# A change to a kernel

A Trainium2 kernel in raw Bass. Each change is traced through the code before it is run; then its result is given, and at the end why.

## The inputs

From the reference program:

~~~python
D_MODEL = 1024
BATCH = 1
SEQ = 1024
DEPTH = 1
GLA_HEADS = 4
GLA_DK = 64
GLA_DV = 128
GLA_RANK = 16
GLA_GATE_TEMP = 16.0
GLA_CHUNK = 64
GLA_WIDTH = GLA_HEADS * GLA_DV
DIFF_HEADS = 4
DIFF_DH = 64
DIFF_DV = 2 * DIFF_DH
DIFF_WIDTH = DIFF_HEADS * DIFF_DV
Q_BLOCK = 128
MIX_WIDTH = GLA_WIDTH + DIFF_WIDTH
REL_BUCKETS = 32
REL_MAX_DIST = 128
D_FF = 2816
CONV_WIDTH = 3
N_MOD = 6
EPS = 1e-6
IN_SIZES = (
    GLA_HEADS * GLA_DK,
    GLA_HEADS * GLA_DK,
    GLA_WIDTH,
    GLA_WIDTH,
    GLA_RANK,
    GLA_RANK,
    DIFF_HEADS * 2 * DIFF_DH,
    DIFF_HEADS * 2 * DIFF_DH,
    DIFF_WIDTH,
)
IN_TOTAL = sum(IN_SIZES)
_first_inputs = first_inputs
_narrow_inputs = first_inputs
DEPTH_2 = 2
GRID_W = 64
CTX_LEN = 256
MIX_WIDTH_2 = D_MODEL
S5_WIDTH = (3 * MIX_WIDTH_2) // 4
FNET_WIDTH = MIX_WIDTH_2 - S5_WIDTH
S5_H = 16
S5_GROUPS = S5_WIDTH // S5_H
S5_P = 64
FNET_GROUPS = 4
FNET_GW = FNET_WIDTH // FNET_GROUPS
POOL_WIDTH = MIX_WIDTH_2 // 2
CONV_K = 3
def setup_inputs(seed=0):
    out = dict(first_inputs(seed))
    for name, value in second_inputs(seed + 1).items():
        if name != "x":
            out[name + "_2"] = value
    return out
def setup_inputs(seed=0):
    import zlib
    import numpy as np
    out = dict(_drawn_inputs(seed))
    spreads = {}
    factors = {'diff_lambda_q1': 30.656,
     'diff_lambda_q2': 8.0,
     'ctx_2': 64.0,
     'c_ctx_2': 64.0,
     'norm_g_2': 8.0,
     'ada_b_2': 3.869,
     's5_lam_re_2': 64.0,
     's5_lam_im_2': 37.728,
     's5_log_step_2': 58.92,
     's5_b_re_2': 49.072,
     's5_b_im_2': 43.24,
     's5_c_re_2': 53.624,
     's5_c_im_2': 50.536,
     's5_d_2': 7.824,
     's5_glu_w_2': 2.905,
     's5_glu_b_2': 42.532,
     'pool_scale_2': 41.186,
     'final_g_2': 8.005}
    for name, (base, spread) in spreads.items():
        noise = np.random.default_rng([zlib.crc32(name.encode()), seed]).standard_normal(out[name].shape)
        drawn = base * np.exp(spread * noise) if base else spread * noise
        out[name] = __import__('jax').numpy.asarray(drawn.astype(out[name].dtype))
    for name, factor in factors.items():
        out[name] = (out[name] * factor).astype(out[name].dtype)
    return out
~~~

## The kernel

This version passes the check below. Parts that the changes do not touch are left out, as marked.

~~~python
import numpy as np
import concourse.bass as bass
from concourse import mybir
from contextlib import ExitStack
F32 = mybir.dt.float32
F32R = mybir.dt.float32r
ACT = mybir.ActivationFunctionType
ALU = mybir.AluOpType
P = 128
D = 1024
L = 1024
KD = D // P
LC = 256
# ... lines 14 to 16 left out
HEADS = 4
DK = 64
CHUNK = 64
NCHUNK = L // CHUNK
TT = L // P
# ... lines 22 to 24 left out
LINE = 2 * L
# ... lines 26 to 29 left out
GROUPS = 48
# ... lines 31 to 45 left out
VEC = {}
_at = 0
for _name, _n in VEC_SIZES:
    VEC[_name] = _at
# ... lines 50 to 53 left out
CONST = {}
_at = 0
for _name, _n in CONST_SIZES:
    CONST[_name] = _at
    _at += _n
NCONST = _at
SH_A, SC_A, G_A, SH_F, SC_F, G_F = (8 * i for i in range(6))
SH_0, SC_0, G_0, SH_1, SC_1, G_1 = (48 + 8 * i for i in range(6))
N_ADA = 96
def in_pairs(engine, n, body, after_first=lambda: None):
# ... lines 64 to 73 left out
class Streams:
    def __init__(self, nc, ctx):
        self.staged = [ctx.enter_context(nc.sbuf_tensor(f"w_staged{s}", [P, D], F32)) for s in range(2)]
        self.hi = [ctx.enter_context(nc.sbuf_tensor(f"w_hi{s}", [P, D], F32R)) for s in range(2)]
        self.lo = [ctx.enter_context(nc.sbuf_tensor(f"w_lo{s}", [P, D], F32R)) for s in range(2)]
        self.loaded = [ctx.enter_context(nc.semaphore(f"w_loaded{s}")) for s in range(2)]
# ... lines 80 to 86 left out
def project(nc, st, name, weights, n, kb, rhs_hi, rhs_lo, tokens, evacuator, evacuate, store=None, before=()):
# ... lines 88 to 91 left out
    with ExitStack() as ctx:
        ps = [ctx.enter_context(nc.psum_tensor(f"ps_{name}{s}", [P, banks * BANK], F32)) for s in range(2)]
        block = ctx.enter_context(nc.Block())
# ... lines 95 to 112 left out
        def take_out(engine, i, s, turn, first):
            engine.wait_ge(st.done, base + i + 1)
            if store is not None and not first:
                engine.wait_ge(store.stored[s], turn * 16)
# ... lines 117 to 130 left out
        def _(pool):
            def low(i, s, turn, first):
                pool.wait_ge(st.hi_ready, base + i + 1)
                nc.gpsimd.tensor_tensor(st.lo[s][:, 0:width], st.staged[s][:, 0:width],
                                        st.hi[s][:, 0:width].bitcast(F32), ALU.subtract).then_inc(st.split, 1)
            in_pairs(pool, n, low, lambda: [b.gpsimd(pool) for b in before])
        @block.vector
        def _(dve):
            for b in before:
                b.vector(dve)
            if evacuator == "vector":
                in_pairs(dve, n, lambda i, s, turn, first: take_out(dve, i, s, turn, first))
# ... lines 143 to 162 left out
class Store:
    def __init__(self, nc, ctx, name, tokens, to):
        self.places = [ctx.enter_context(nc.sbuf_tensor(f"{name}_place{s}", [P, tokens], F32)) for s in range(2)]
        self.stored = [ctx.enter_context(nc.semaphore(f"{name}_stored{s}")) for s in range(2)]
        self.to = to
class Norms:
    def __init__(self, nc, ctx):
        self.gained = ctx.enter_context(nc.semaphore("norm_gained"))
        self.squared = ctx.enter_context(nc.semaphore("norm_squared"))
# ... lines 172 to 176 left out
        self.scaled = ctx.enter_context(nc.semaphore("norm_scaled"))
# ... lines 178 to 187 left out
    def sync(self, sp):
        pass
    def scalar(self, act):
        pass
    def vector(self, dve):
        pass
    def gpsimd(self, pool):
        pass
    def tensor(self, pe):
        pass
class InverseRms(Part):
    def __init__(self, nc, g, nm, ctx, name, x, kb, tokens, rstd=None, psum=None, squares=None):
        self.nc, self.g, self.nm, self.x, self.kb = nc, g, nm, x, kb
# ... lines 201 to 205 left out
        self.rstd = self.acc[:, :] if rstd is None else rstd
        self.cols = ctx.enter_context(nc.sbuf_tensor(f"rms_cols_{name}", [P, tokens // P], F32))
        if psum is None:
            psum = ctx.enter_context(nc.psum_tensor(f"ps_{name}", [P, -(-tokens // BANK) * BANK], F32))
# ... lines 210 to 214 left out
    def scalar(self, act):
        nc, nm = self.nc, self.nm
        def square(k, s, turn, first):
            if not first:
                act.wait_ge(nm.added, self.strips0 + k - 1)
            nc.scalar.activation(self.sq[s][:, :], strip(self.x, k), ACT.Square).then_inc(nm.squared, 1)
        in_pairs(act, self.kb, square)
        act.wait_ge(nm.inverted, 2 * self.n0 + 1)
        nc.scalar.activation(self.cols[:, :], self.cols[:, :], ACT.Sqrt).then_inc(nm.rooted, 1)
    def vector(self, dve):
        nc, nm = self.nc, self.nm
# ... lines 226 to 234 left out
        nc.vector.tensor_scalar(self.cols[:, :], self.ps[:, 0:self.tiles], 1.0 / (self.kb * P), EPS,
                                ALU.mult, ALU.add).then_inc(nm.inverted, 1)
        dve.wait_ge(nm.rooted, self.n0 + 1)
        nc.vector.reciprocal(self.cols[:, :], self.cols[:, :]).then_inc(nm.inverted, 1)
        dve.wait_ge(nm.spread, self.n0 + 1)
        nc.vector.tensor_copy(self.rstd, self.ps[:, 0:self.tiles * P]).then_inc(nm.scaled, 1)
        dve.wait_ge(nm.scaled, self.scaled0 + 1)
    def tensor(self, pe):
        nc, nm = self.nc, self.nm
# ... lines 244 to 249 left out
        for j in range(self.tiles):
            last = nc.tensor.matmul(self.ps[:, j * P:(j + 1) * P], self.cols[:, j:j + 1].to_broadcast([P, P]),
                                    self.g.consts[:, CONST["ident"]:CONST["ident"] + P], start=True, stop=True)
        last.then_inc(nm.spread, 1)
class NormaliseSplit(InverseRms):
    def __init__(self, nc, g, nm, ctx, name, x, kb, tokens, weight, scale, shift, hi, lo, psum=None, squares=None):
        super().__init__(nc, g, nm, ctx, name, x, kb, tokens, None, psum, squares)
        self.gain = ctx.enter_context(nc.sbuf_tensor(f"gain_{name}", [P, kb], F32))
        self.weight, self.scale, self.shift, self.hi, self.lo = weight, scale, shift, hi, lo
        self.split0, self.gain0 = nm.n_split, nm.n_gains
        nm.n_split += kb
        nm.n_gains += 1
        nm.n_scaled += 2 * kb
    def vector(self, dve):
        nc, nm, t = self.nc, self.nm, self.sq
# ... lines 265 to 268 left out
        def scale(k, s, turn, first):
            if not first:
                dve.wait_ge(nm.split, self.split0 + k - 1)
            nc.vector.tensor_tensor(t[s][:, :], strip(self.x, k), self.rstd, ALU.mult).then_inc(nm.scaled, 1)
            dve.wait_ge(nm.scaled, scaled0 + k * 2 + 1)
            nc.vector.tensor_scalar(t[s][:, :], t[s][:, :], self.gain[:, bass.ds(k, 1)], self.shift[:, bass.ds(k, 1)],
                                    ALU.mult, ALU.add).then_inc(nm.scaled, 1)
        in_pairs(dve, self.kb, scale)
    def scalar(self, act):
        super().scalar(act)
        scaled0 = self.scaled0 + 1
        def high(k, s, turn, first):
            act.wait_ge(self.nm.scaled, scaled0 + k * 2 + 2)
            self.nc.scalar.copy(strip(self.hi, k), self.sq[s][:, :]).then_inc(self.nm.hi_ready, 1)
        in_pairs(act, self.kb, high)
    def gpsimd(self, pool):
        def low(k, s, turn, first):
            pool.wait_ge(self.nm.hi_ready, self.split0 + k + 1)
            self.nc.gpsimd.tensor_tensor(strip(self.lo, k), self.sq[s][:, :], strip(self.hi, k).bitcast(F32),
                                         ALU.subtract).then_inc(self.nm.split, 1)
        in_pairs(pool, self.kb, low)
class SplitParts(Part):
    def __init__(self, nc, nm, x, kb, hi, lo):
        self.nc, self.nm, self.x, self.kb, self.hi, self.lo = nc, nm, x, kb, hi, lo
        self.split0 = nm.n_split
        nm.n_split += kb
    def scalar(self, act):
        def high(k, s, turn, first):
            self.nc.scalar.copy(strip(self.hi, k), strip(self.x, k)).then_inc(self.nm.hi_ready, 1)
        in_pairs(act, self.kb, high)
    def gpsimd(self, pool):
        def low(k, s, turn, first):
            pool.wait_ge(self.nm.hi_ready, self.split0 + k + 1)
            self.nc.gpsimd.tensor_tensor(strip(self.lo, k), strip(self.x, k), strip(self.hi, k).bitcast(F32),
                                         ALU.subtract).then_inc(self.nm.split, 1)
        in_pairs(pool, self.kb, low)
class LoadStrips(Part):
    def __init__(self, x, dram, loaded):
        self.x, self.dram, self.loaded = x, dram, loaded
    def sync(self, sp):
        sp.dma_start(self.x, self.dram.rearrange("(k p) t -> p k t", p=P)).then_inc(self.loaded, 16)
    def vector(self, dve):
        dve.wait_ge(self.loaded, 16)
class SpillStrips(Part):
    def __init__(self, x, dram, norm, spilled):
        self.x, self.dram, self.norm, self.spilled = x, dram, norm, spilled
# ... lines 315 to 327 stand in the diff
    BEFORE = PIECES - BATCHES
    HALF = KD // 2 * BANK
    with ExitStack() as ctx:
        consts_loaded = ctx.enter_context(nc.semaphore("consts_loaded"))
        silu_ready = ctx.enter_context(nc.semaphore("ada_silu_ready"))
        w_loaded = [ctx.enter_context(nc.semaphore(f"ada_loaded{s}")) for s in range(4)]
        half_done = ctx.enter_context(nc.semaphore("ada_half_done"))
# ... lines 335 to 342 left out
        ps_mod = ctx.enter_context(nc.psum_tensor("ps_mod", [P, BANK], F32))
        mod = ps_mod[:, 0:3 * N_ADA].rearrange("p (n c) -> p n c", c=3)
# ... lines 345 to 349 left out
        block = ctx.enter_context(nc.Block())
        @block.sync
        def _(sp):
            sp.dma_start(g.vecs[:, :], g.dram["vecs"]).then_inc(consts_loaded, 16)
            sp.dma_start(g.consts[:, :], g.dram["consts"]).then_inc(consts_loaded, 16)
# ... lines 355 to 362 left out
            sp.dma_start(x_in, g.dram["x"].rearrange("(k p) t -> p k t", p=P)).then_inc(x_loaded, 16)
            sp.wait_ge(x_loaded, 16)
        @block.scalar
        def _(act):
# ... lines 367 to 369 left out
            for j, name in enumerate(("c", "c2", "cctx")):
                last = nc.scalar.activation(cond[:, :, j], g.vecs[:, VEC[name]:VEC[name] + KD], ACT.Silu)
# ... lines 372 to 383 left out
        def _(pool):
            mat_pool(pool)
        @block.tensor
        def _(pe):
            line_pe(pe, ps[0])
            pe.wait_ge(silu_ready, 1)
            def turn_row(i, s):
                pe.wait_ge(row_ready, i + 1)
                for q in range(BANK // P):
                    last = nc.tensor.matmul(mod[:, bass.ds(i * (BANK // P) + q, 1), :].rearrange("p a c -> p (a c)"),
                                            row[s][:, q * P:(q + 1) * P], g.consts[0:3, CONST["ident"]:CONST["ident"] + 3],
# ... lines 395 to 434 left out
        block = ctx.enter_context(nc.Block())
        @block.sync
        def _(sp):
            def load(i, s, turn, first):
                if not first:
                    sp.wait_ge(st.split, base + i - 1)
                sp.dma_start(st.staged[s][:, :], g.dram["w_v"][bass.ds(i, 1), :, :].rearrange("a p n -> p (a n)")
                             ).then_inc(st.loaded[s], 16)
            in_pairs(sp, n, load)
# ... lines 444 to 460 left out
        def _(pool):
            def low(i, s, turn, first):
                pool.wait_ge(st.hi_ready, base + i + 1)
                nc.gpsimd.tensor_tensor(st.lo[s][:, :], st.staged[s][:, :], st.hi[s][:, :].bitcast(F32),
                                        ALU.subtract).then_inc(st.split, 1)
            in_pairs(pool, n, low)
# ... lines 467 to 491 left out
        def _(dve):
            for i in range(n):
                dve.wait_ge(turned, i + 1)
                nc.vector.tensor_copy(vtok[:, :, i, :], ps_t[i % 2][:, :, :]).then_inc(stored, 1)
# ... lines 496 to 516 left out
        block = ctx.enter_context(nc.Block())
        @block.sync
        def _(sp):
            for d in range(2):
                sp.dma_start(dec_w[32 * d:32 * d + 16, :], g.dram["dec_w"][d]).then_inc(dec_loaded, 16)
            bias_image(g, sp, image_stored)
# ... lines 523 to 597 left out
        block = ctx.enter_context(nc.Block())
# ... lines 599 to 636 left out
        block = ctx.enter_context(nc.Block())
# ... lines 638 to 669 left out
        def _(dve):
            for n, h, t in steps:
                dve.wait_ge(scored, n + 1)
                if n >= 2:
                    dve.wait_ge(done, n - 1)
                nc.vector.tensor_tensor(att[n % 2][:, :, :], ps_a[n % 2][:, :, :], masks, ALU.mult).then_inc(masked, 1)
        @block.scalar
        def _(act):
            for n, h, t in steps:
                act.wait_ge(done, n + 1)
                nc.scalar.copy(out[:, h, t * P:(t + 1) * P], ps_o[n % 2][:, 0:P]).then_inc(taken, 1)
def head_norms(nc, g, name, o, weight, factor, gate, out):
    with ExitStack() as ctx:
        sq = ctx.enter_context(nc.sbuf_tensor(f"hsq_{name}", [P, HEADS, L], F32))
        cols = ctx.enter_context(nc.sbuf_tensor(f"hcols_{name}", [P, HEADS * TT], F32))
# ... lines 685 to 689 left out
        block = ctx.enter_context(nc.Block())
        @block.scalar
        def _(act):
            for h in range(HEADS):
                nc.scalar.activation(sq[:, h, :], o[:, h, :], ACT.Square).then_inc(by_act, 1)
            act.wait_ge(by_dve, 1)
            nc.scalar.activation(cols[:, :], cols[:, :], ACT.Sqrt).then_inc(by_act, 1)
            if gate is not None:
                for h in range(HEADS):
                    nc.scalar.activation(gate[:, h, :], gate[:, h, :], ACT.Silu).then_inc(by_act, 1)
# ... lines 700 to 714 left out
        def _(dve):
            dve.wait_ge(summed, 1)
            nc.vector.tensor_scalar(cols[:, :], ps[:, 0, 0:HEADS * TT], 1.0 / P, EPS, ALU.mult, ALU.add).then_inc(by_dve, 1)
            dve.wait_ge(by_act, HEADS + 1)
            nc.vector.reciprocal(cols[:, :], cols[:, :]).then_inc(by_dve, 1)
            dve.wait_ge(by_dve, 2)
            nc.vector.tensor_scalar(cols[:, :], cols[:, :], factor, None, ALU.mult).then_inc(by_dve, 1)
# ... lines 722 to 730 left out
def bias_line(nc, g, ctx):
    table = ctx.enter_context(nc.sbuf_tensor("rel_table", [BUCKETS, HEADS], F32))
    onehot = ctx.enter_context(nc.sbuf_tensor("bucket_onehot", [BUCKETS, LINE], F32))
    line = ctx.enter_context(nc.sbuf_tensor("bias_line_sb", [HEADS, LINE], F32))
    loaded = ctx.enter_context(nc.semaphore("bias_loaded"))
# ... lines 736 to 745 left out
    def tensor(pe, ps):
        pe.wait_ge(loaded, 32)
        for i, a in enumerate(range(0, LINE, BANK)):
            if i:
                pe.wait_ge(copied, i)
            nc.tensor.matmul(ps[0:HEADS, 0:BANK], table[:, :], onehot[:, a:a + BANK], start=True, stop=True).then_inc(looked_up, 1)
        pe.wait_ge(copied, LINE // BANK)
    def vector(dve, ps):
        for i, a in enumerate(range(0, LINE, BANK)):
            dve.wait_ge(looked_up, i + 1)
            nc.vector.tensor_copy(line[:, a:a + BANK], ps[0:HEADS, 0:BANK]).then_inc(copied, 1)
    return load, store, tensor, vector
def bias_image(g, sp, image_stored):
    for t in range(TT):
        rows = bass.AP(tensor=g.dram["line"].tensor, offset=L - P - t * P, ap=[[LINE, HEADS], [1, P], [1, L]])
        sp.dma_start(g.dram["bias"][:, t * P:(t + 1) * P, :], rows).then_inc(image_stored, 16)
def diff_lambda(nc, g, lam, ctx):
    rows = ctx.enter_context(nc.sbuf_tensor("lambda_rows", [P, 4, DK], F32))
    prod = ctx.enter_context(nc.sbuf_tensor("lambda_prod", [P, DK], F32))
    dots = ctx.enter_context(nc.sbuf_tensor("lambda_dots", [P, 2], F32))
    loaded = ctx.enter_context(nc.semaphore("lambda_loaded"))
    by_dve = ctx.enter_context(nc.semaphore("lambda_by_dve"))
    by_act = ctx.enter_context(nc.semaphore("lambda_by_act"))
    def load(act):
        act.dma_start(rows[:, :, :].rearrange("p a d -> p (a d)"), g.dram["lambda"].to_broadcast([P, 4 * DK])).then_inc(loaded, 16)
    def scalar(act):
        act.wait_ge(by_dve, 2)
        nc.scalar.activation(dots[:, :], dots[:, :], ACT.Exp).then_inc(by_act, 1)
    def vector(dve):
        dve.wait_ge(loaded, 16)
        for j in range(2):
            if j:
                dve.wait_ge(by_dve, j)
            nc.vector.tensor_tensor_reduce(prod[:, :], rows[:, 2 * j, :], rows[:, 2 * j + 1, :], 1.0, 0.0,
                                           ALU.mult, ALU.add, dots[:, j:j + 1]).then_inc(by_dve, 1)
        dve.wait_ge(by_act, 1)
        nc.vector.tensor_tensor(lam, dots[:, 0:1], dots[:, 1:2], ALU.subtract).then_inc(by_dve, 1)
        dve.wait_ge(by_dve, 3)
        nc.vector.tensor_scalar(lam, lam, LAMBDA_INIT, None, ALU.add)
    return load, scalar, vector
class Positions(Part):
    def __init__(self, nc, g, ctx, room):
        self.nc, self.g = nc, g
        self.row, self.part, self.step = room[:, 0, :].bitcast(mybir.dt.int32), room[:, 1, :].bitcast(mybir.dt.int32), room[:, 2:4, :]
        self.loaded = ctx.enter_context(nc.semaphore("pos_loaded"))
        self.by_dve = ctx.enter_context(nc.semaphore("pos_by_dve"))
    def sync(self, sp):
        sp.dma_start(self.row, self.g.dram["positions"]).then_inc(self.loaded, 16)
    def vector(self, dve):
        v, part, by_dve = self.nc.vector, self.part, self.by_dve
        high, low = self.step[:, 0, 0:L - 1], self.step[:, 1, 0:L - 1]
        dve.wait_ge(self.loaded, 16)
        v.tensor_scalar(part[:, :], self.row[:, :], 12, None, ALU.arith_shift_right).then_inc(by_dve, 1)
        dve.wait_ge(by_dve, 1)
        v.tensor_tensor(high, part[:, 1:L], part[:, 0:L - 1], ALU.subtract).then_inc(by_dve, 1)
        dve.wait_ge(by_dve, 2)
        v.tensor_scalar(part[:, :], self.row[:, :], 4095, None, ALU.bitwise_and).then_inc(by_dve, 1)
        dve.wait_ge(by_dve, 3)
        v.tensor_tensor(low, part[:, 1:L], part[:, 0:L - 1], ALU.subtract).then_inc(by_dve, 1)
# ... lines 805 to 812 left out
def general_bias(nc, g, image_stored):
# ... lines 814 to 816 left out
    with ExitStack() as ctx:
        def tile(name, shape, dt=F32):
            return ctx.enter_context(nc.sbuf_tensor(name, shape, dt))
# ... lines 820 to 825 left out
        loaded = ctx.enter_context(nc.semaphore("general_loaded"))
# ... lines 827 to 829 left out
        block = ctx.enter_context(nc.Block())
        @block.sync
        def _(sp):
            uneven = sp.value_load(g.uneven[0:1, 0:1], min_val=0, max_val=1)
            with sp.If(uneven > 0):
                sp.dma_start(pos_k[:, :], g.dram["positions"].to_broadcast([P, L])).then_inc(loaded, 16)
                sp.dma_start(pos_q[:, :], g.dram["pos_columns"]).then_inc(loaded, 16)
                sp.dma_start(table[:, :, :].rearrange("p b h -> p (b h)"), g.dram["rel_row"].to_broadcast([P, BUCKETS * HEADS])).then_inc(loaded, 16)
                sp.dma_start(edges[:, :], g.dram["edges"].to_broadcast([P, EDGES])).then_inc(loaded, 16)
# ... lines 839 to 844 left out
        def _(dve):
            v = nc.vector
            uneven = dve.value_load(g.uneven[0:1, 0:1], min_val=0, max_val=1)
            with dve.If(uneven > 0):
                dve.wait_ge(loaded, 64)
                for i, (pos, part, hi, lo) in enumerate(((pos_k, part_k, k_hi, k_lo), (pos_q, part_q, q_hi, q_lo))):
                    v.tensor_scalar(part[:, :], pos[:, :], 12, None, ALU.arith_shift_right).then_inc(prepared, 1)
                    dve.wait_ge(prepared, 4 * i + 1)
                    v.tensor_copy(hi[:, :], part[:, :]).then_inc(prepared, 1)
                    dve.wait_ge(prepared, 4 * i + 2)
                    v.tensor_scalar(part[:, :], pos[:, :], 4095, None, ALU.bitwise_and).then_inc(prepared, 1)
                    dve.wait_ge(prepared, 4 * i + 3)
                    v.tensor_copy(lo[:, :], part[:, :]).then_inc(prepared, 1)
# ... lines 858 to 905 left out
        block = ctx.enter_context(nc.Block())
# ... lines 907 to 918 left out
        def tile(x, n):
            return x[:, bass.ds(n * P, P)]
        @block.sync
        def _(sp):
            sp.wait_ge(image_stored, 16 * TT)
            def load(h, n, s, known, before):
                if known >= 2:
                    sp.wait_ge(by_dve, (n - 2) * E + 2)
                sp.dma_start(bias[s][:, :], g.dram["bias"].rearrange("h r k -> (h r) k")[bass.ds(n * P, P), :]).then_inc(bias_loaded[s], 16)
            steps(sp, load)
# ... lines 929 to 1022 left out
def gated_ffn(nc, g, st, x, hi, lo, ps_dn, before):
# ... lines 1024 to 1026 left out
    with ExitStack() as ctx:
        def tile(name, shape, dt=F32):
            return ctx.enter_context(nc.sbuf_tensor(name, shape, dt))
# ... lines 1030 to 1037 left out
        block = ctx.enter_context(nc.Block())
# ... lines 1039 to 1047 left out
        def _(sp):
            def load(i, s, turn, first):
                if not first:
                    sp.wait_ge(st.split, base + i - 1)
                sp.dma_start(st.staged[s][:, :], g.dram["w_ff"][bass.ds(i, 1), :, :].rearrange("a p n -> p (a n)")
                             ).then_inc(st.loaded[s], 16)
            in_pairs(sp, n, load)
# ... lines 1055 to 1067 left out
        def _(pe):
# ... lines 1069 to 1080 left out
            def down_rows(i, s, m, p, first):
                pe.wait_ge(st.split, base + i + 1)
                pe.wait_ge(by_dve, m * 6 + 6)
                for k in range(KD):
                    if not (first and k < 2):
                        pe.wait_ge(added, m * 8 + (k - 1))
                    for part, (w, r) in enumerate(((st.hi, a_hi), (st.hi, a_lo), (st.lo, a_hi))):
                        for a in range(0, L, BANK):
                            last = nc.tensor.matmul(ps_dn[k % 2][:, a:a + BANK], w[s][:, k * P:(k + 1) * P],
                                                    r[p][:, a:a + BANK], start=(part == 0), stop=(part == 2))
# ... lines 1091 to 1108 left out
        def _(act):
            def strip(j, p):
                first = isinstance(j, int)
                for which, t in enumerate((t_gate, t_val)):
# ... lines 1113 to 1116 left out
                    nc.scalar.activation(t[:, :], ps_up[which][:, :], ACT.Identity, scale=tap(1, col),
                                         bias=g.vecs[:, bass.ds(col + VEC["conv_b"], 1)]).then_inc(by_act, 1)
# ... lines 1119 to 1128 left out
        def _(dve):
# ... lines 1130 to 1151 left out
                dve.wait_ge(by_act, j * 4 + 2)
                dve.wait_ge(by_dve, j * 6 + 4)
                nc.vector.tensor_tensor(t_val[:, :], t_val[:, :], t_gate[:, :], ALU.mult).then_inc(by_dve, 1)
                dve.wait_ge(by_act, j * 4 + 4)
                nc.vector.tensor_tensor(a_lo[p][:, :], t_val[:, :], a_hi[p][:, :].bitcast(F32), ALU.subtract).then_inc(by_dve, 1)
            before.vector(dve)
            strips(dve, strip)
# ... lines 1159 to 1182 stand in the diff
    EXP_STEPS = 3 + len(LN_2) + len(INVERSE_FACTORIALS) + 3
    TWO_PI = (6.28125, 0.0019350051879882812, 3.019915981956753e-07)
    ROUND = 12582912.0
    def tile(name, cols):
        return ctx.enter_context(nc.sbuf_tensor(name, [P, cols], F32))
    lam = tile("s5_lam", 3 * GROUPS)
# ... lines 1189 to 1192 left out
    loaded = ctx.enter_context(nc.semaphore("s5_loaded"))
    by_dve = ctx.enter_context(nc.semaphore("s5_by_dve"))
    by_act = ctx.enter_context(nc.semaphore("s5_by_act"))
    part = lambda t, i: t[:, i * GROUPS:(i + 1) * GROUPS]
    lam_re, lam_im, step = part(lam, 0), part(lam, 1), part(lam, 2)
    ar, ai, turns, sin, sin_h, mag, cos, f_re, f_im, den, t0, t1 = (part(w, i) for i in range(12))
    power = lambda k: (part(pw, 2 * k), part(pw, 2 * k + 1))
    lb_re, lb_im = power(1)
    def scalar(act):
        act.dma_start(lam[:, :], g.dram["s5_lam"]).then_inc(loaded, 16)
        act.dma_start(b_in[:, :], g.dram["s5_b"]).then_inc(loaded, 16)
        act.dma_start(f.c_in[:, :, :, :].rearrange("p a g h -> p (a g h)"), g.dram["s5_c"]).then_inc(loaded, 16)
        act.wait_ge(loaded, 48)
        act.wait_ge(by_dve, 2 * EXP_STEPS + 9)
        nc.scalar.activation(sin, ai, ACT.Sin).then_inc(by_act, 1)
        nc.scalar.activation(sin_h, turns, ACT.Sin).then_inc(by_act, 1)
    def vector(dve):
# ... lines 1210 to 1257 left out
        wide = lambda a: a.unsqueeze(2).to_broadcast([P, GROUPS, SH])
# ... lines 1259 to 1292 left out
def s5_matrices(nc, g, f, ctx, params_ready):
# ... lines 1294 to 1318 left out
    def vector(dve):
# ... lines 1320 to 1332 left out
        def batch(b, s, turn, first):
# ... lines 1334 to 1344 left out
            v.tensor_tensor(bp[s][:, 0], groups(f.bb_re, b).unsqueeze(2).to_broadcast(bshape),
                            groups(f.pw_b[:, 0], b).unsqueeze(3).to_broadcast(bshape), ALU.mult).then_inc(by_dve, 1)
            v.tensor_tensor(t_b, groups(f.bb_im, b).unsqueeze(2).to_broadcast(bshape),
                            groups(f.pw_b[:, 1], b).unsqueeze(3).to_broadcast(bshape), ALU.mult).then_inc(by_dve, 1)
# ... lines 1349 to 1351 left out
            v.tensor_tensor(cp[s][:, 0], groups(f.c_in[:, 0], b).unsqueeze(2).to_broadcast(cshape),
                            groups(f.pw_x[:, 0], b).unsqueeze(3).to_broadcast(cshape), ALU.mult).then_inc(by_dve, 1)
            v.tensor_tensor(t_c, groups(f.c_neg, b).unsqueeze(2).to_broadcast(cshape),
                            groups(f.pw_x[:, 1], b).unsqueeze(3).to_broadcast(cshape), ALU.mult).then_inc(by_dve, 1)
# ... lines 1356 to 1361 left out
    def gpsimd(pool):
        v = nc.gpsimd
        pool.wait_ge(params_ready, 1)
        def batch(b, s, turn, first):
# ... lines 1366 to 1374 left out
            v.tensor_tensor(bp[s][:, 1], groups(f.bb_re, b).unsqueeze(2).to_broadcast(bshape),
                            groups(f.pw_b[:, 1], b).unsqueeze(3).to_broadcast(bshape), ALU.mult).then_inc(by_pool, 1)
            v.tensor_tensor(t_b, groups(f.bb_im, b).unsqueeze(2).to_broadcast(bshape),
                            groups(f.pw_b[:, 0], b).unsqueeze(3).to_broadcast(bshape), ALU.mult).then_inc(by_pool, 1)
# ... lines 1379 to 1381 left out
            v.tensor_tensor(cp[s][:, 1], groups(f.c_neg, b).unsqueeze(2).to_broadcast(cshape),
                            groups(f.pw_x[:, 0], b).unsqueeze(3).to_broadcast(cshape), ALU.mult).then_inc(by_pool, 1)
            v.tensor_tensor(t_c, groups(f.c_in[:, 0], b).unsqueeze(2).to_broadcast(cshape),
                            groups(f.pw_x[:, 1], b).unsqueeze(3).to_broadcast(cshape), ALU.mult).then_inc(by_pool, 1)
# ... lines 1386 to 1432 left out
def scan_beside_projections(nc, g, f, st, u, hist, hi, lo, over_hi, over_lo, x_spilled):
    N = GROUPS // GB
    S = 2
# ... lines 1436 to 1454 left out
    with ExitStack() as ctx:
# ... lines 1456 to 1476 left out
        block = ctx.enter_context(nc.Block())
        @block.sync
        def _(sp):
# ... lines 1480 to 1487 left out
            def matrices(b, s, turn, first):
                if not first:
                    sp.wait_ge(updated, b - 1)
                sp.dma_start(bt[s], g.dram["bt"].rearrange("b k p n -> (b k) p n")[bass.ds(b, 1), :, :]
                             .rearrange("a p (r n) -> p (a r) n", n=LC)).then_inc(bt_loaded[s], 16)
            in_pairs(sp, 2 * N, matrices)
            def put(j, s):
                sp.wait_ge(st.evacuated, taken + j + (S + 1))
                sp.dma_start(g.dram["z"][bass.ds(j, 1), :, :].rearrange("a p (r t) -> p (a r) t", t=LC), z[s]).then_inc(z_stored[s], 16)
# ... lines 1497 to 1514 left out
            for i in range(S):
                sp.dma_start(g.dram["yf"][i].rearrange("p (r t) -> p r t", t=LC), low[:, i * PER:(i + 1) * PER, :]).then_inc(y_stored, 16)
# ... lines 1517 to 1590 left out
        def _(act):
            for i in range(S):
                act.wait_ge(st.done, base + i + 1)
                nc.scalar.copy(u_f[:, i * PER:(i + 1) * PER, :], ps_b[:, i, :].rearrange("p (a t) -> p a t", t=LC)).then_inc(st.evacuated, 1)
# ... lines 1595 to 1600 left out
            def gate(j, s, turn, first):
# ... lines 1602 to 1604 left out
                nc.scalar.activation(z[s], ps_b[:, s, :].rearrange("p (r t) -> p r t", t=LC), ACT.Silu).then_inc(st.evacuated, 1)
# ... lines 1606 to 1614 left out
            nc.scalar.copy(low, ps_a[:, :, :, :].rearrange("p i c (r t) -> p (i c r) t", t=LC)).then_inc(by_act, 1)
# ... lines 1616 to 1654 left out
        loaded = [ctx.enter_context(nc.semaphore(f"s5_out_loaded{s}")) for s in range(2)]
# ... lines 1656 to 1661 left out
        block = ctx.enter_context(nc.Block())
# ... lines 1663 to 1694 left out
        def _(dve):
            def batch(b, s, turn, first):
                if not first:
                    dve.wait_ge(done, b - 1)
                for c in range(2):
                    last = nc.vector.tensor_copy(states[s][upper, c, :, ::-1], of(upper, NCTX, b, c))
                last.then_inc(gathered[1], 1)
            in_pairs(dve, N, batch)
# ... lines 1703 to 1724 left out
class LoadGelu(Part):
    def __init__(self, nc, g, nm, ctx, ya, hi, lo):
        self.nc, self.g, self.nm, self.ya, self.hi, self.lo = nc, g, nm, ya, hi, lo
        self.loaded = ctx.enter_context(nc.semaphore("ya_loaded"))
        self.split0 = nm.n_split
        nm.n_split += K5
# ... lines 1731 to 1734 left out
    def sync(self, sp):
        for t in range(CT):
            sp.dma_start(self.ya[:, :, t * NLAT:(t + 1) * NLAT], self.g.dram["y"][t * SH:(t + 1) * SH, :, :]
                         .rearrange("h g c -> (h g) c").rearrange("(s p) c -> p s c", p=P)).then_inc(self.loaded, 16)
    def scalar(self, act):
        act.wait_ge(self.loaded, 16 * CT)
        def high(k, s, turn, first):
            self.nc.scalar.copy(self.plain(self.hi, k), self.in_order(k)).then_inc(self.nm.hi_ready, 1)
        in_pairs(act, K5, high)
    def gpsimd(self, pool):
        def low(k, s, turn, first):
            pool.wait_ge(self.nm.hi_ready, self.split0 + k + 1)
            self.nc.gpsimd.tensor_tensor(self.plain(self.lo, k), self.in_order(k), self.plain(self.hi, k).bitcast(F32),
                                         ALU.subtract).then_inc(self.nm.split, 1)
        in_pairs(pool, K5, low)
# ... lines 1750 to 1752 left out
        loaded = ctx.enter_context(nc.semaphore("even_z_loaded"))
        gated = ctx.enter_context(nc.semaphore("even_gated"))
        block = ctx.enter_context(nc.Block())
        @block.sync
        def _(sp):
            sp.dma_start(y[:, :, :], g.dram["z"].rearrange("k p t -> p k t")).then_inc(loaded, 16)
            sp.dma_start(yf[:, :, :], g.dram["yf"].rearrange("i p t -> p i t")).then_inc(loaded, 16)
        @block.vector
        def _(dve):
            for k in range(K5):
                nc.vector.tensor_tensor(sig[:, k, :].rearrange("p (c t) -> p c t", t=CT), sig[:, k, :].rearrange("p (c t) -> p c t", t=CT),
                                        ya[:, k, :].rearrange("p (t c) -> p c t", t=CT), ALU.mult).then_inc(gated, 1)
            dve.wait_ge(loaded, 32)
            for k in range(K5):
                dve.wait_ge(gated, k + 1)
                nc.vector.tensor_tensor(y[:, k, :], y[:, k, :], sig[:, k, :], ALU.mult)
            for k in range(K5, KD):
                nc.vector.tensor_tensor(y[:, k, :], y[:, k, :], yf[:, k - K5, :], ALU.mult)
def pool_and_conv(nc, g, proj, y):
    PADDED = L + 16
    S = 4
    with ExitStack() as ctx:
# ... lines 1775 to 1780 left out
        loaded = ctx.enter_context(nc.semaphore("pool_loaded"))
# ... lines 1782 to 1784 left out
        block = ctx.enter_context(nc.Block())
        @block.sync
        def _(sp):
            sp.dma_start(pw[:, :, :], g.dram["pool_w"].rearrange("s p n -> p s n")).then_inc(loaded, 16)
            for s in range(S):
                sp.dma_start(inv[:, s, :], g.dram["pool_inv"][s:s + 1, :].to_broadcast([P, L])).then_inc(loaded, 16)
# ... lines 1791 to 1822 left out
        def _(pe):
            pe.wait_ge(loaded, 16 * (S + 1))
            for s in range(S):
                pe.wait_ge(pooled, s + 1)
                for a in range(0, L, BANK):
                    last = nc.tensor.matmul(ps[:, s, a:a + BANK], pw[:, s, :], proj[:, s, a:a + BANK], start=True, stop=True)
                last.then_inc(multiplied, 1)
def store_output(nc, g, x, rstd):
    with ExitStack() as ctx:
        scaled = ctx.enter_context(nc.semaphore("out_scaled"))
        stored = ctx.enter_context(nc.semaphore("out_stored"))
        block = ctx.enter_context(nc.Block())
        @block.vector
        def _(dve):
            for k in range(KD):
                nc.vector.scalar_tensor_tensor(x[:, k, :], x[:, k, :], g.vecs[:, VEC["final_g"] + k:VEC["final_g"] + k + 1],
                                               rstd, ALU.mult, ALU.mult).then_inc(scaled, 1)
        @block.sync
        def _(sp):
            for k in range(KD):
                sp.wait_ge(scaled, k + 1)
                sp.dma_start(g.dram["out"][k * P:(k + 1) * P, :], x[:, k, :]).then_inc(stored, 16)
            sp.wait_ge(stored, 16 * KD)
class Tiles:
    pass
def build(nc, dram, stop=None):
    g, f = Tiles(), Tiles()
    g.dram = dram
    whole = ExitStack()
    with whole:
        def tile(ctx, name, shape, dt=F32, side="left"):
            return ctx.enter_context(nc.sbuf_tensor(name, shape, dt, side=side))
        def semaphore(name):
            return whole.enter_context(nc.semaphore(name))
        g.vecs = tile(whole, "vecs", [P, NVEC])
        g.consts = tile(whole, "consts", [P, NCONST])
        g.ones = tile(whole, "ones", [P, P])
        g.uneven = tile(whole, "uneven", [1, 1], mybir.dt.int32)
        g.mod = tile(whole, "mod", [P, N_ADA, 3])
        lam = tile(whole, "lam", [P, 1])
        f.a1, f.a2 = tile(whole, "s5_a1", [P, 2 * GROUPS]), tile(whole, "s5_a2", [P, 2 * GROUPS])
        nm = Norms(nc, whole)
        x_loaded = [semaphore(f"x_loaded{i}") for i in range(4)]
        x_spilled = semaphore("x_spilled")
        def vec(name, n=KD, at=0):
            return g.vecs[:, VEC[name] + at:VEC[name] + at + n]
        def mod(at, c):
            return g.mod[:, at:at + KD, c]
        def residual(x, at, c):
            gates = mod(at, c)
# ... lines 1873 to 1880 left out
        mixing, reading, values = (whole.enter_context(ExitStack()) for _ in range(3))
        proj = tile(mixing, "proj", [P, N_IN, L], side="right")
        x_in = tile(reading, "x_in", [P, KD, L], side="right")
        with ExitStack() as ctx:
# ... lines 1885 to 1888 left out
            setup(nc, g, f, lam[:, :], x_in[:, :, :], x_loaded[0], proj)
# ... lines 1890 to 1892 left out
        with ExitStack() as ctx:
            hi, lo = tile(ctx, "h_hi", [P, KD, L], F32R), tile(ctx, "h_lo", [P, KD, L], F32R)
            with ExitStack() as inner:
                norm = NormaliseSplit(nc, g, nm, inner, "n1", x_in, KD, L, vec("attn_norm"), mod(SC_A, 0), mod(SH_A, 0), hi, lo,
                                      squares=[proj[:, s, :] for s in range(2)])
                project(nc, st, "in", g.dram["w_in"], N_IN, KD, hi, lo, L, "vector", into(proj), before=(norm,))
# ... lines 1899 to 1903 left out
        with ExitStack() as ctx:
            kst_tok = tile(ctx, "kst_tok", [P, 4, TT, P])
            o_a = kst_tok[:, :, :, :].rearrange("p c t n -> p c (t n)")
            with ExitStack() as inner:
# ... lines 1908 to 1913 left out
            head_norms(nc, g, "gla", o_a, lambda h: vec("gla_norm", 1, h), 1.0, proj[:, RG:RG + HEADS, :], proj[:, RG:RG + HEADS, :])
# ... lines 1915 to 1918 left out
        head_norms(nc, g, "diff", proj[:, QD:QD + HEADS, :], lambda h: vec("diff_norm", 1), 1.0 - LAMBDA_INIT, None, proj[:, QD:QD + HEADS, :])
# ... lines 1920 to 1923 left out
        with ExitStack() as ctx:
            hi, lo = tile(ctx, "mix_hi", [P, KD, L], F32R), tile(ctx, "mix_lo", [P, KD, L], F32R)
            project(nc, st, "mix", g.dram["w_out"], KD, KD, hi, lo, L, "vector", residual(x, G_A, 0),
                    before=(SplitParts(nc, nm, proj[:, RG:RG + KD, :], KD, hi, lo), LoadStrips(x[:, :, :], g.dram["x"], x_loaded[1])))
        mixing.close()
        if stop == "mix":
            return
        with ExitStack() as ctx:
            hi, lo = tile(ctx, "f_hi", [P, KD, L], F32R), tile(ctx, "f_lo", [P, KD, L], F32R)
            ps_dn = [ctx.enter_context(nc.psum_tensor(f"ps_dn{s}", [P, L], F32)) for s in range(2)]
            norm = NormaliseSplit(nc, g, nm, ctx, "n2", x, KD, L, vec("ffn_norm"), mod(SC_F, 0), mod(SH_F, 0),
                                  hi, lo, ps_dn[0])
# ... lines 1936 to 1945 stand in the diff
            hi, lo = tile(parts, "e_hi", [P, KD, LS], F32R), tile(parts, "e_lo", [P, KD, LS], F32R)
            with ExitStack() as inner:
                to_u = Store(nc, inner, "u", LS, lambda i: g.dram["u"][bass.ds(i * P, P), :, :].rearrange("p j c -> p (j c)"))
                def chunked(i, s, ps):
                    return nc.vector.tensor_copy(to_u.places[s][:, :].rearrange("p (j c) -> p j c", j=CT),
# ... lines 1951 to 1959 stand in the diff
                        before=(latents, SpillStrips(x[:, :, :], g.dram["x2"], latents, x_spilled)))
            u = x[:, :, :].rearrange("p k t -> p (k t)")[:, 0:GROUPS * NC5].rearrange("p (g c) -> p g c", c=NC5)
            hist = tile(scanning, "s5_hist", [P, NC5 + 1, 2, GROUPS], side="right")
            parts.close()
            over_hi, over_lo = tile(ctx, "over_hi", [P, KD, LS]), tile(ctx, "over_lo", [P, KD, LS])
            scan_beside_projections(nc, g, f, st, u, hist, hi, lo, over_hi, over_lo, x_spilled)
# ... lines 1966 to 1971 left out
        with ExitStack() as ctx:
            ya, sig = tile(ctx, "ya", [P, K5, L]), tile(ctx, "glu", [P, K5, L])
            with ExitStack() as inner:
                hi, lo = tile(inner, "ya_hi", [P, K5, L], F32R), tile(inner, "ya_lo", [P, K5, L], F32R)
                gelu = LoadGelu(nc, g, nm, inner, ya[:, :, :], hi, lo)
                def gate(i, s, ps):
                    return nc.scalar.activation(sig[:, bass.ds(i, 1), :].rearrange("p a t -> p (a t)"), ps, ACT.Sigmoid,
                                                bias=g.vecs[:, bass.ds(i + VEC["glu_b"], 1)])
# ... lines 1980 to 1984 left out
        with ExitStack() as ctx:
            hi, lo = tile(ctx, "y_hi", [P, KD, L], F32R), tile(ctx, "y_lo", [P, KD, L], F32R)
            project(nc, st, "eo", g.dram["w_eo"], KD, KD, hi, lo, L, "vector", residual(x, G_0, 1),
                    before=(SplitParts(nc, nm, y, KD, hi, lo), LoadStrips(x[:, :, :], g.dram["x2"], x_loaded[3])))
# ... lines 1989 to 1991 left out
        with ExitStack() as ctx:
            proj = tile(ctx, "odd_proj", [P, KD, L])
            with ExitStack() as inner:
                hi, lo = tile(inner, "o_hi", [P, KD, L], F32R), tile(inner, "o_lo", [P, KD, L], F32R)
                norm = NormaliseSplit(nc, g, nm, inner, "n5", x, KD, L, vec("norm_g", KD, KD), mod(SC_1, 1),
                                      mod(SH_1, 1), hi, lo)
                def times(out, at):
                    return lambda i, s, ps: nc.vector.tensor_tensor(strip(out, i + at), ps, strip(out, i + at), ALU.mult)
                project(nc, st, "oz", g.dram["w_oz"], KD, KD, hi, lo, L, "scalar",
                        lambda i, s, ps: nc.scalar.activation(strip(odd, i), ps, ACT.Silu), before=(norm,))
# ... lines 2002 to 2005 left out
        with ExitStack() as ctx:
# ... lines 2007 to 2009 left out
        with ExitStack() as ctx:
            rstd = tile(ctx, "rstd_6", [P, L])
            alone(nc, InverseRms(nc, g, nm, ctx, "n6", x, KD, L, rstd[:, :]))
            store_output(nc, g, x, rstd[:, :])
# ... lines 2014 to 2024 left out
def _constants():
# ... lines 2026 to 2037 left out
    code = lambda a: np.concatenate([np.sin(a), np.cos(a)], axis=-1).T.reshape(4, P, -1).transpose(1, 0, 2).reshape(P, -1)
    parts = [np.eye(P), fwd, bwd, double(np.cos(angle)), double(np.sin(angle)), code(rr), code(cc)]
# ... lines 2040 to 2103 left out
    dram = {n: nc.dram_tensor(f"in_{n}", v.shape, mybir.dt.int32 if v.dtype == np.int32 else F32, kind="ExternalInput").ap() for n, v in arrays.items()}
# ... lines 2105 to 2115 left out
~~~

## The check

Each version is built for the chip and then run in the instruction-level simulator with its race detector on. The run must end, and the outputs must be finite and agree with the reference within bounds. A version can fail by a data race, a semaphore race, a deadlock, NaN or inf, wrong values, a read of memory that it has not written, or a refusal by the build. The simulator fills memory that was never written with NaN and refuses most reads of bytes that still belong to an earlier tile.

## Change 1, to the kernel above

~~~diff
--- before.py
+++ after.py
@@ -315,13 +315,28 @@
     def sync(self, sp):
         sp.wait_ge(self.norm.nm.split, self.norm.split0 + self.norm.kb)
         sp.dma_start(self.dram.rearrange("(k p) t -> p k t", p=P), self.x).then_inc(self.spilled, 16)
-def alone(nc, part):
+def alone(nc, *parts):
     with nc.Block() as block:
-        block.sync(part.sync)
-        block.scalar(part.scalar)
-        block.vector(part.vector)
-        block.gpsimd(part.gpsimd)
-        block.tensor(part.tensor)
+        @block.sync
+        def _(sp):
+            for part in parts:
+                part.sync(sp)
+        @block.scalar
+        def _(act):
+            for part in parts:
+                part.scalar(act)
+        @block.vector
+        def _(dve):
+            for part in parts:
+                part.vector(dve)
+        @block.gpsimd
+        def _(pool):
+            for part in parts:
+                part.gpsimd(pool)
+        @block.tensor
+        def _(pe):
+            for part in parts:
+                part.tensor(pe)
 def setup(nc, g, f, lam, x_in, x_loaded, room):
     PIECES = N_ADA * P // BANK
     BATCHES = GROUPS // MB
@@ -1159,24 +1174,28 @@
             accumulate(KF - 1, base + n, False)
     st.strips += n
     st.loads = [loads[0] + 16 * (n // 2), loads[1] + 16 * (n // 2)]
-def into_block_two(nc, g, nm, x, rstd):
-    rows = g.consts[:, CONST["pos_row"]:CONST["pos_row"] + 64].rearrange("p (k r) -> p k r", r=16)
-    cols = g.consts[:, CONST["pos_col"]:CONST["pos_col"] + 256].rearrange("p (k c) -> p k c", c=64)
-    with ExitStack() as ctx:
-        scaled = ctx.enter_context(nc.semaphore("x2_scaled"))
-        block = ctx.enter_context(nc.Block())
-        @block.vector
-        def _(dve):
-            for k in range(KD):
-                nc.vector.scalar_tensor_tensor(x[:, k, :], x[:, k, :], g.vecs[:, VEC["final_norm"] + k:VEC["final_norm"] + k + 1],
-                                               rstd, ALU.mult, ALU.mult).then_inc(scaled, 1)
-        @block.gpsimd
-        def _(pool):
-            for k in range(KD):
-                pool.wait_ge(scaled, k + 1)
-                grid = x[:, k, :].rearrange("p (r c) -> p r c", c=64)
-                code = (rows[:, k, :].unsqueeze(2) if k < KD // 2 else cols[:, k - KD // 2, :].unsqueeze(1)).to_broadcast([P, 16, 64])
-                nc.gpsimd.tensor_tensor(grid, grid, code, ALU.add)
+class IntoBlockTwo(Part):
+    BY_POOL = KD - 2
+    def __init__(self, nc, g, ctx, x, rstd):
+        self.nc, self.g, self.x, self.rstd = nc, g, x, rstd
+        self.scaled = ctx.enter_context(nc.semaphore("x2_scaled"))
+    def add_code(self, engine, k):
+        rows = self.g.consts[:, CONST["pos_row"]:CONST["pos_row"] + 64].rearrange("p (k r) -> p k r", r=16)
+        cols = self.g.consts[:, CONST["pos_col"]:CONST["pos_col"] + 256].rearrange("p (k c) -> p k c", c=64)
+        grid = self.x[:, k, :].rearrange("p (r c) -> p r c", c=64)
+        code = (rows[:, k, :].unsqueeze(2) if k < KD // 2 else cols[:, k - KD // 2, :].unsqueeze(1)).to_broadcast([P, 16, 64])
+        engine.tensor_tensor(grid, grid, code, ALU.add)
+    def vector(self, dve):
+        for k in range(KD):
+            self.nc.vector.scalar_tensor_tensor(self.x[:, k, :], self.x[:, k, :], self.g.vecs[:, VEC["final_norm"] + k:VEC["final_norm"] + k + 1],
+                                                self.rstd, ALU.mult, ALU.mult).then_inc(self.scaled, 1)
+        for k in range(self.BY_POOL, KD):
+            dve.wait_ge(self.scaled, k + 1)
+            self.add_code(self.nc.vector, k)
+    def gpsimd(self, pool):
+        for k in range(self.BY_POOL):
+            pool.wait_ge(self.scaled, k + 1)
+            self.add_code(self.nc.gpsimd, k)
 def s5_parameters(nc, g, f, ctx, params_ready):
     LN_2 = (0.693145751953125, 1.4286068203094172e-06)
     INVERSE_FACTORIALS = [1 / 40320, 1 / 5040, 1 / 720, 1 / 120, 1 / 24, 1 / 6, 1 / 2, 1.0]
@@ -1936,10 +1955,6 @@
             gated_ffn(nc, g, st, x, hi, lo, ps_dn, norm)
         if stop == "ffn":
             return
-        with ExitStack() as ctx:
-            rstd = tile(ctx, "rstd_3", [P, L])
-            alone(nc, InverseRms(nc, g, nm, ctx, "n3", x, KD, L, rstd[:, :]))
-            into_block_two(nc, g, nm, x, rstd[:, :])
         scanning = whole.enter_context(ExitStack())
         with ExitStack() as ctx:
             parts = ctx.enter_context(ExitStack())
@@ -1951,9 +1966,10 @@
                                                  ps.rearrange("p (c j) -> p j c", j=CT))
                 xc = tile(inner, "x_ctx", [P, KD, LC])
                 with ExitStack() as norm:
-                    alone(nc, LoadStrips(xc[:, :, :], g.dram["ctx"], x_loaded[2]))
-                    alone(nc, NormaliseSplit(nc, g, nm, norm, "nc", xc, KD, LC, vec("norm_g"), mod(SC_0, 2),
-                                             mod(SH_0, 2), hi[:, :, 0:LC], lo[:, :, 0:LC]))
+                    rms = InverseRms(nc, g, nm, norm, "n3", x, KD, L)
+                    alone(nc, rms, IntoBlockTwo(nc, g, norm, x, rms.rstd), LoadStrips(xc[:, :, :], g.dram["ctx"], x_loaded[2]),
+                          NormaliseSplit(nc, g, nm, norm, "nc", xc, KD, LC, vec("norm_g"), mod(SC_0, 2),
+                                         mod(SH_0, 2), hi[:, :, 0:LC], lo[:, :, 0:LC]))
                 latents = NormaliseSplit(nc, g, nm, inner, "n4", x, KD, L, vec("norm_g"), mod(SC_0, 1),
                                          mod(SH_0, 1), hi[:, :, LC:LS], lo[:, :, LC:LS])
                 project(nc, st, "u", g.dram["w_u"], K5, KD, hi, lo, LS, "vector", chunked, to_u,
~~~

### Trace

1. The diff, hunk by hunk.
 - `alone(nc, *parts)`: several parts now share one `nc.Block()`. Each engine runs its method of part 1, then part 2, and so on.
 - `into_block_two` becomes `IntoBlockTwo`. DVE scales strips 0 to 7 of `x`, then adds the code to strips 6 and 7; Pool adds strips 0 to 5. It uses semaphore `x2_scaled`.
 - The separate context with `rstd_3`, the alone-run "n3" norm and `into_block_two` goes away.
 - At the context norm, two `alone` calls become one with four parts: `rms` ("n3", on `x`, `rstd=None`), `IntoBlockTwo`, `LoadStrips(xc, ..., x_loaded[2])`, `NormaliseSplit("nc", xc, ...)`. The buffers touched are `x`, `xc`, `acc` of n3, `hi/lo[:, :, 0:LC]`, `ps_n3` and `ps_nc`.

2. `alone` itself. In the old form each part had its own block, and the end of that block stood between parts. In the new form nothing stands between part p and part p+1 except program order on each engine and the waits in the parts. The removed boundaries are n3 to add, add to load, and load to "nc" norm. Each needs its own check.

3. Boundary n3 to `IntoBlockTwo`. Does DVE read `rstd` before it is complete? `rms.vector` ends with `nc.vector.tensor_copy(self.rstd, ...).then_inc(nm.scaled, 1)` and `dve.wait_ge(nm.scaled, self.scaled0 + 1)`. The first `scalar_tensor_tensor` follows on DVE after that wait, so `rstd` is settled.
 Does DVE overwrite strips of `x` while ACT still squares them? ACT's eight squares precede its `Sqrt`, which increments `nm.rooted`. DVE waits `nm.rooted >= n0 + 1` before the reciprocal, and `nm.spread` before the copy. ACT's `Sqrt` follows the squares on ACT, and the values also feed the column sums that make `nm.inverted` possible. The summing lines 226 to 234 are left out, but the chain reaches DVE before the scaling begins.

4. `rstd=None`: `self.rstd = self.acc[:, :]`. The spread result lands on the accumulator of the squares. PE's last use of the sums precedes `ps[:, 0:tiles]` being read by DVE for `inverted`; the copy into `acc` comes after `nm.spread`. `NormaliseSplit` passes `None` as well; n3 is built with `L` tokens, so the width [P, L] suits `scalar_tensor_tensor` on a [P, 1024] strip.

5. `IntoBlockTwo` counts. DVE increments `scaled` to 1..8.
 - Pool, k=0: waits 1, adds strip 0. k=3: waits 4, with `rows[:, 3, :]`. k=5: waits 6, with `cols[:, 1, :]`.
 - DVE, k=6: waits 7, adds `cols[:, 2, :]`. k=7: waits 8, adds `cols[:, 3, :]`.
 The adds of Pool and DVE touch different strips. DVE's own read-after-write is fenced by the semaphore wait, which the Trainium skill's Vector engine page asks for. Pool instructions each take a strip that no earlier Pool instruction wrote, so the note on unsynchronised Q7 cores is not met. Operands are SBUF, fp32, legal on both engines. The adds carry no increment; their readers are in the later `project` block.

6. Boundary load to "nc" norm. Who orders the DMA into `xc` before each engine reads it?
 The write: `sp.dma_start(self.x, ...).then_inc(self.loaded, 16)` on SP, at the start of the block, since `rms.sync` and `IntoBlockTwo.sync` are the empty `Part` methods.
 The only wait on it: `LoadStrips.vector`, `dve.wait_ge(self.loaded, 16)`. `LoadStrips` has no `scalar` method, so ACT inherits `pass`.

7. ACT's stream, written out. First `rms.scalar`: eight squares of `x`, then `act.wait_ge(nm.inverted, 2 * n0 + 1)`, then `Sqrt`. Next come two empty methods. Then `NormaliseSplit.scalar` calls `super().scalar(act)`:
 - k=0: `first` is true, so `act.wait_ge(nm.added, ...)` is skipped; `activation(self.sq[0], strip(xc, 0), ACT.Square)` reads `xc[:, 0, :]`.
 - the following strip of the first pair takes slot 1; the wait value `strips0 + k - 1` at k=1 would be `strips0 + 0`, which needs nothing of the new norm.
 - k=2: waits `nm.added >= strips0 + 1`, which needs the new norm's first strip added.
 - k=7: waits `strips0 + 6`.
 So the k=0 read of `xc` has no wait on `x_loaded[2]`.

8. Could another wait carry the order to ACT indirectly? The last event ACT takes in before the k=0 square is `nm.inverted >= 2 * n0 + 1`, incremented by DVE inside `rms.vector`. DVE meets `dve.wait_ge(self.loaded, 16)` only later, after `rms.vector` and `IntoBlockTwo.vector`. That increment therefore happens before DVE knows of the load. `nm.added` values that ACT awaited in `rms` belong to the n3 strips and say nothing of the DMA either. `InverseRms.scalar` and `NormaliseSplit.scalar` are printed whole, so no hidden line can hold a wait there. The order is missing.

9. Does timing hide it? The [P, 8, 256] load is 1 MiB, and the Trainium skill's DMA page gives some microseconds for that size. ACT first spends eight 1024-wide squares, near 1.1 µs each by the ScalarE page, plus the wait for the sums. The data will most likely have landed, so values would probably be right. The same DMA page leaves only the full semaphore increment as proof of landing, and ACT never sees it. A race detector that follows order, not time, finds the pair DMA write / ACT read of `xc[:, 0, :]`.

10. Remaining places, briefly.
 - Deadlock: SP waits on nothing; DVE gets `loaded` from SP; ACT's squares run ahead by at most the pair, then DVE follows. No cycle appears.
 - Shared semaphores of `nm`: `rms` is built before "nc", so its counts come first, matching the order of parts on each engine.
 - PSUM: `ps_n3` takes 2 banks and `ps_nc` 1, beside whatever is open.
 - SBUF: the tiles of n3 and "nc" close with `norm` before n4's equally wide ones open, so growth is small.
 - Pool's `low` for "nc" waits `hi_ready`, downstream of DVE's load wait.

11. Weighing. The scaling, the code adds and the counts hold. The lost block end between `LoadStrips` and the "nc" norm leaves ACT's first square of `xc` unordered with the DMA that fills it, on every schedule. Stale or unwritten data would appear only if the DMA were late, which is less likely here. The forecast is that the race detector stops on `xc`.

Verdict before the run: it fails with a data race (chance of passing: 4 in 100).

### Result

The version failed with a data race.

~~~text
RaceCondition: Single-core race (core 0)
READ(x_ctx) without proper synchronization with prior op WRITE(x_ctx) that updates x_loaded2 to 16, but this READ only waited on x_loaded2 >= 0. The prior op is SDMA packets on HWDGE queue of SP (qSPDynamicHW) engines 0,1,2,3,4,5,6,7,8,9,10,11,12,13,14,15 (#194 on engine 0).
Prior Instruction I-8256 :  SP DMACopy out=[dt.float32@x_ctx_set:[[2048, 128], [256, 8], [1, 256]]] in=[dt.float32@in_ctx_set:[[256, 128], [32768, 8], [1, 256]]] queue=qSPDynamicHW mode=Copy oob_is_err=True cce_op=AluOpType.bypass single_packet=False ant_dge_precooked=True  update:S[x_loaded2]+=16
Current Instruction I-8294 : ACT Activation out=[dt.float32@sq_nc0_set:[[256, 128], [1, 256]]] in=[dt.float32@x_ctx_set:[[2048, 128], [1, 256]], 0, 1, 0] func=ActivationFunctionType.Square  update:S[norm_squared]++1
~~~

## Trying a fix

Steps 6 to 8 found it: I-8256 is the SP load that raises `x_loaded2` to 16, I-8294 ACT's k=0 square of `xc` into `sq_nc0`, having waited for 0. With `LoadStrips` first, DVE's existing wait precedes the `nm.inverted` increment that ACT awaits.

~~~diff
--- before.py
+++ after.py
@@ -1968,5 +1968,5 @@
                 with ExitStack() as norm:
                     rms = InverseRms(nc, g, nm, norm, "n3", x, KD, L)
-                    alone(nc, rms, IntoBlockTwo(nc, g, norm, x, rms.rstd), LoadStrips(xc[:, :, :], g.dram["ctx"], x_loaded[2]),
+                    alone(nc, LoadStrips(xc[:, :, :], g.dram["ctx"], x_loaded[2]), rms, IntoBlockTwo(nc, g, norm, x, rms.rstd),
                           NormaliseSplit(nc, g, nm, norm, "nc", xc, KD, LC, vec("norm_g"), mod(SC_0, 2),
                                          mod(SH_0, 2), hi[:, :, 0:LC], lo[:, :, 0:LC]))
~~~

DVE now meets `loaded >= 16` before `rms.vector`, so its `nm.inverted` increment carries the landed load to ACT ahead of every read of `xc`. `Pool` already relies on such a chain when `low` reads `st.staged` after `hi_ready` alone. SP issues the load without waiting, so no cycle arises. `LoadStrips` takes no count and no space. The remaining risk is a later fault in the merged block, which the first one hid. Chance of passing: 88 in 100.

The patched version passed the check.

The run confirms that the patched version passes with the load's wait ahead of DVE's n3 work; it was not run on a chip. The patch cures the fault but adds more order than needed: n3's sums and the code adds now wait for the context load, giving up that overlap. The forecast's "`Pool` already relies on such a chain" is likely, since `project`'s wait on the load is in left-out lines.

## Why change 1 failed

The rule that decides the case is that a wait orders the engine that makes it and whatever that engine signals afterwards, not what it signalled before. The DMA page supports the other half: only the full 16 means that all data landed.

Before the change, the end of a block of its own, which DVE reached only after `dve.wait_ge(self.loaded, 16)`, protected ACT's reads of `xc`. A chip has no order in the failing version either; a late load would give stale squares. The n3 work makes that unlikely (not run).

The trace in hindsight. The forecast was right. Steps 6 to 8 decided it, and they hold.

Step 1's list of the buffers touched is incomplete: it leaves out `sq_nc0`, which the message names as the output of the racing square.

Step 3 rests in part on left-out lines, as it says. Step 10's PSUM remark on what is open, and the order of counts, rest on unprinted lines too. The patched version moves only `LoadStrips` and leaves the Pool and DVE code adds as they were, so its pass settles those doubts for the simulator.

To carry over. When parts that each had their own block are merged into one, check every engine that uses what a DMA or another engine accessed in an earlier part for its own path of waits and signals from that access, since a wait on one engine orders only that engine and what it later signals.
